# A change to a kernel

A Trainium2 kernel in Tile for eight cores. Each change is traced through the code before it is run; then its result is given, and at the end why.

## The inputs

From the reference program:

~~~python
D_MODEL = 2048
BATCH = 1
SEQ = 256
DEPTH = 2
N_A_LAYERS = DEPTH // 2
N_B_LAYERS = DEPTH - N_A_LAYERS
EPS = 1e-6
SSM_EXPAND = 2
D_INNER = SSM_EXPAND * D_MODEL
SSM_HEAD_DIM = 64
SSM_HEADS = D_INNER // SSM_HEAD_DIM
SSM_GROUPS = 8
SSM_HEADS_PER_GROUP = SSM_HEADS // SSM_GROUPS
D_STATE = 128
CONV_WIDTH = 4
SSD_CHUNK = 128
D_BC = SSM_GROUPS * D_STATE
D_XBC = D_INNER + 2 * D_BC
D_IN_PROJ = D_INNER + D_XBC + SSM_HEADS
ATT_HEAD_DIM = 128
ATT_HEADS = D_MODEL // ATT_HEAD_DIM
D_ATT = ATT_HEADS * ATT_HEAD_DIM
Q_BLOCK = 128
FFN_MULT_OF = 256
D_FF = -(-8 * D_MODEL // (3 * FFN_MULT_OF)) * FFN_MULT_OF
kernel_name = 'yoco_mamba2_fox_hybrid'
~~~

The reference program's inputs, by name, type and shape, before any split over the cores:

~~~text
x: bfloat16 [1, 256, 2048]
a_norm_w: bfloat16 [1, 2048]
a_in_proj: bfloat16 [1, 2048, 10304]
a_conv_w: bfloat16 [1, 4, 6144]
a_conv_b: bfloat16 [1, 6144]
a_dt_bias: bfloat16 [1, 64]
a_A_log: bfloat16 [1, 64]
a_D: bfloat16 [1, 64]
a_gnorm_w: bfloat16 [1, 4096]
a_out_proj: bfloat16 [1, 4096, 2048]
kv_norm_w: bfloat16 [2048]
w_kvf: bfloat16 [2048, 4112]
b_f: bfloat16 [16]
k_norm_w: bfloat16 [128]
b_norm_w: bfloat16 [1, 2048]
w_q: bfloat16 [1, 2048, 2048]
q_norm_w: bfloat16 [1, 128]
w_o: bfloat16 [1, 2048, 2048]
ffn_norm_w: bfloat16 [2, 2048]
w_gate_up: bfloat16 [2, 2048, 11264]
w_down: bfloat16 [2, 5632, 2048]
~~~

## The kernel

This version passes the check below. Parts that the changes do not touch are left out, as marked.

~~~python
import concourse.bass as bass
import concourse.tile as tile
from concourse import mybir
F32 = mybir.dt.float32
F16 = mybir.dt.float16
BF = mybir.dt.bfloat16
ACT = mybir.ActivationFunctionType
ALU = mybir.AluOpType
AX = mybir.AxisListType
G8 = [list(range(8))]
EPS = 1e-6
NSLOT = 13
WSLOT = 4224
AHEAD = 800000
CLOSE = 850000
def input_shard_spec():
    c = ("core_a", "core_b", "hbm")
    return {
        "a_out_proj": (None, c, None),
        "w_down": (None, c, None),
        "w_q": (None, None, c),
        "w_o": (None, c, None),
    }
def kernel(tc, ins, outs):
    nc = tc.nc
    V, S, T, Pq, SP = nc.vector, nc.scalar, nc.tensor, nc.gpsimd, nc.sync
    from contextlib import ExitStack
    with ExitStack() as es:
        es.enter_context(tc.manual_schedule())
        pool = lambda n, b, **k: es.enter_context(tc.tile_pool(name=n, bufs=b, **k))
        cst = pool("cst", 1)
# ... lines 32 to 40 left out
        def tt(shape, dt, name):
            return tmp.tile(shape, dt, name=name, tag=share.get(name, name))
        bank_order = [3, 0, 2, 4, 6, 1, 7]
        SMALL = 5
        nbank = [0]
        def acc(dt=F32, b=None):
            if b is None:
                b = bank_order[nbank[0] % 7]
                nbank[0] += 1
            return psb.tile([128, 512], dt, name="acc", tag=f"b{b}")
        big = acc
        mm = lambda out, l, r, st, sp: T.matmul(out, lhsT=l, rhs=r, start=st, stop=sp, skip_group_check=True)
        dz = cst.tile([128, 256], BF, name="dz")
        V.memset(dz[:], 0.0)
        dq = acc(F32, 1)
        def spin(n):
            for _ in range(n):
                mm(dq[:, 0:256], dz[:, 0:128], dz[:], True, True)
        spin(9)
        S.preload_act_table_set("natural_log_exp_and_others")
        vec = cst.tile([16, 128], BF, name="vec")
        vecb = cst.tile([42, 128], BF, name="vecb")
        cw = cst.tile([5, 768], BF, name="cw")
        rowv = cst.tile([1, 18], BF, name="rowv")
        dcb = cst.tile([128, 4], BF, name="dcb")
        r2 = lambda ap: ap.rearrange("(b c) -> b c", c=128)
        S.dma_start(out=vec[:], in_=r2(ins["a_norm_w"][0, :]))
        xt, xo = [], []
        for h in range(2):
            t = tt([128, 2048], BF, name=f"xt{h}")
            S.dma_start(out=t[:], in_=ins["x"][0, h * 128:(h + 1) * 128, :])
            xt.append(t)
        ones32 = cst.tile([128, 128], F32, name="ones32")
        V.memset(ones32[:], 1.0)
        I32 = cst.tile([128, 128], F32, name="I32")
        Pq.affine_select(I32[:], ones32[:], [[1, 128]], ALU.is_equal, 0.0, base=0, channel_multiplier=-1)
        Ibf = cst.tile([128, 128], BF, name="Ibf")
        V.tensor_copy(Ibf[:], I32[:])
        ps = nc.sync.partition_id()
        pa = nc.scalar.partition_id()
        pp = nc.gpsimd.partition_id()
        cwi, cbi = ins["a_conv_w"], ins["a_conv_b"]
        g2 = lambda ap: ap.rearrange("p (g c) -> p g c", g=2)
        Pq.dma_start(out=g2(cw[0:4, 512:768]), in_=g2(cwi[0, :, 4096:6144])[:, :, bass.ds(pp * 128, 128)])
        Pq.dma_start(out=cw[0:4, 0:512], in_=cwi[0, :, bass.ds(pp * 512, 512)])
        Pq.dma_start(out=g2(cw[4:5, 512:768]), in_=g2(cbi[0:1, 4096:6144])[:, :, bass.ds(pp * 128, 128)])
        Pq.dma_start(out=cw[4:5, 0:512], in_=cbi[0:1, bass.ds(pp * 512, 512)])
        for lo, n, src in ((0, 8, ins["a_dt_bias"][0:1, bass.ds(pp * 8, 8)]), (8, 8, ins["a_A_log"][0:1, bass.ds(pp * 8, 8)])):
            Pq.dma_start(out=rowv[:, lo:lo + n], in_=src)
        Pq.dma_start(out=rowv[:, 16:18], in_=ins["b_f"][bass.ds(pp * 2, 2)].unsqueeze(0))
        def late_loads():
            Pq.dma_start(out=vecb[0:4, :], in_=r2(ins["a_gnorm_w"][0, bass.ds(pp * 512, 512)]))
            for h in range(2):
                t = tt([128, 256], BF, name=f"xo{h}")
# ... lines 95 to 107 left out
        def wdma(out, in_, throttle=AHEAD):
# ... lines 109 to 112 left out
            if throttle:
                left = throttle - n
                for name, m in reversed(wdmas):
                    left -= m
                    if left < 0:
                        tc.add_manual_dep(i, name, mybir.DependencyInfo(mybir.DependencyClass.Sync, mybir.DependencyReason.DATA), reason="queue depth")
                        break
            wdmas.append((i.name, n))
        def wtile():
            return wp.tile([128, WSLOT], BF, name="w", tag="w")
        def load_cols(src, col, n=256, throttle=AHEAD, parts=None):
            t = wtile()[:, 0:16 * n].rearrange("p (k c) -> p k c", k=16)
            for i in range(4):
                for lo, sz, c in (parts or ((0, n, col),)):
                    wdma(t[:, 4 * i:4 * i + 4, lo:lo + sz], kp(src[i * 512:(i + 1) * 512, bass.ds(c, sz)]), throttle)
            return [t[:, i, :] for i in range(16)]
        ip = ins["a_in_proj"][0]
        wdtt = cst.tile([128, 16, 8], BF, name="wdt")
        wfb = cst.tile([128, 16, 2], BF, name="wfb")
# ... lines 132 to 135 left out
        wz = [load_cols(ip, ps * 512 + i * 256, 256, False) for i in range(2)]
        def load_rows(src, nfull, last, throttle=AHEAD):
            res = []
            n = nfull + (1 if last else 0)
# ... lines 140 to 151 left out
            return res
        def load_rows_k(src):
            t = wtile()[:, 0:4096].rearrange("p (k c) -> p k c", k=16)
            for i in range(4):
                wdma(t[:, 4 * i:4 * i + 4, :], kp(src[i * 512:(i + 1) * 512, :]))
            return [t[:, i, :] for i in range(16)]
        def load_gu(l, near):
            w = ins["w_gate_up"][l]
            ts = []
            for p, parts in enumerate((((0, 704, 0), (704, 64, 5632 + 640)), ((768, 640, 5632),))):
                for g in range(6):
# ... lines 163 to 166 left out
                    for lo, sz, off in parts:
                        if sz == 64:
                            wdma(ts[g][:, 0:n, lo:lo + sz], kp(w[rows, bass.ds(ps * 704 + off, sz)]), near[p])
                        else:
                            for i in range(n):
                                k = g * 3 + i
                                wdma(ts[g][:, i, lo:lo + sz], w[k * 128:k * 128 + 128, bass.ds(ps * 704 + off, sz)], near[p])
            return [ts[k // 3][:, k % 3, :] for k in range(16)]
        anw = cst.tile([128, 16], F32, name="anw")
        q = acc(BF, 2)
        T.transpose(q[:, 0:16], vec[:], Ibf[0:16, 0:16])
        V.tensor_copy(anw[:], q[:, 0:16])
        spin(8)
        def rsq(out, ss, n):
            w = out.shape[1]
            t = tt([128, 4], F32, name="rsqt")
            Pq.tensor_scalar(out=t[:, 0:w], in0=ss, scalar1=1.0 / n, scalar2=EPS, op0=ALU.mult, op1=ALU.add)
            Pq.tensor_tensor(out=out, in0=t[:, 0:w], in1=mhalf[:, 0:w], op=ALU.pow)
        def softplus_tail(x, w, nm):
            t = tt([128, 8], F32, name="sp_" + nm)
            V.scalar_tensor_tensor(out=t[:, 0:w], in0=x, scalar=-1.0, in1=x, op0=ALU.mult, op1=ALU.max)
            S.activation(t[:, 0:w], t[:, 0:w], ACT.Exp, scale=-1.0)
            S.activation(t[:, 0:w], t[:, 0:w], ACT.Ln, bias=1.0)
            return t[:, 0:w]
        def bcast_rows(rst, nm, half=None, b=SMALL):
            q = acc(F32, b)
            mm(q[:, 0:128], rst.to_broadcast([128, 128]), I32[:], True, True)
            t = tt([128, 128], F32, name="rb_" + nm)
            S.copy(t[:], q[:, 0:128])
            if half is None:
                return t
            t2 = tt([128, 128], F16, name="rh_" + nm)
            S.copy(t2[:], q[:, 0:128])
            return t, t2
        rcvA = [cst.tile([128, 2, 8, 128], F16, name=f"rcvA{h}") for h in range(2)]
        rcvG = [cst.tile([128, 8 * 129], F32, name=f"rcvG{h}") for h in range(2)]
        v16 = lambda lo, n, dt: [t[:, lo:lo + 8 * n].bitcast(dt).rearrange("p (r c) -> p r c", r=8) for t in rcvG]
        rcvB = list(zip(v16(0, 64, F16), v16(512, 65, F16)))
        r32B = [t[:, 512:1032].rearrange("p (r c) -> p r c", r=8) for t in rcvG]
        rcvD = v16(0, 128, BF)
        KB = [2 * r + b for b in range(2) for r in range(8)]
        hk = lambda h, k: rcvB[h][k % 2][:, k // 2, 0:128]
        resZ = cst.tile([128, 2048], F16, name="resZ")
        I2 = cst.tile([128, 128], F16, name="I2")
        hres = [cst.tile([128, 2, 128], F32, name=f"hres{h}") for h in range(2)]
        cc = es.enter_context(tc.collective(replica_groups=G8, shared_outs=[t[:] for t in rcvA + rcvG], sems=35))
        semi = iter(cc.sems)
        def partials_mm(w, rhs, bs=(None,) * 4, mid={}):
            bk = [acc(F32, b) for b in bs]
            for m in range(16):
                if m in mid:
                    mid[m]()
                c = (2 * (m % 8) + m // 8) * 128
                for k in range(len(w)):
                    mm(bk[m // 4][:, (m % 4) * 128:(m % 4 + 1) * 128], w[k][:, c:c + 128], rhs[k], k == 0, k == len(w) - 1)
            if 16 in mid:
                mid[16]()
            return bk
        class Send:
            def __init__(self, h, scale=1.0):
                self.h, self.scale = h, scale
                self.snd = tt([128, 2, 8, 128], F16, name=f"snd{h}")
            def evict(self, i, bank, eng, lo=0, hi=512):
                d = self.snd[:, i // 2, 4 * (i % 2):4 * (i % 2) + 4, :].rearrange("p a b -> p (a b)")[:, lo:hi]
                if eng is S:
                    S.activation(d, bank[:, lo:hi], ACT.Copy, scale=self.scale)
                else:
                    V.tensor_scalar(out=d, in0=bank[:, lo:hi], scalar1=self.scale, scalar2=None, op0=ALU.mult)
            def go(self, b):
                s, dst = next(semi), rcvA[self.h][:, b]
                inc = cc.remote_dma_broadcast_einops(dst, self.snd[:, b], remote_sem=s, rearrange="R p S f -> S p R f")
                cc.wait_inc(s, inc, acquire=[dst])
        def send(bk, h, engs=(V, S, V, S)):
            x = Send(h)
            for i in range(4):
                x.evict(i, bk[i], engs[i])
                if i % 2:
                    x.go(i // 2)
        def reduce(h, bs=(0, 1)):
            for b in bs:
                r = rcvA[h][:, b]
                t1 = tt([128, 4, 128], F16, name=f"t1_{h}")
                t2 = tt([128, 2, 128], F32, name=f"t2_{h}")
                V.tensor_tensor(out=t1[:], in0=r[:, 0:4, :], in1=r[:, 4:8, :], op=ALU.add)
                V.tensor_tensor(out=t2[:], in0=t1[:, 0:2, :], in1=t1[:, 2:4, :], op=ALU.add)
                V.tensor_tensor(out=t2[:, 0, :], in0=t2[:, 0, :], in1=t2[:, 1, :], op=ALU.add)
                V.tensor_tensor(out=hres[h][:, b, :], in0=hres[h][:, b, :], in1=t2[:, 0, :], op=ALU.add)
        rst = [None, None]
        def reduce_pe(h, q, b):
            for r in range(8):
                mm(q[:, b * 128:(b + 1) * 128], I16[:], rcvA[h][:, b, r, :], False, r == 7)
        class Gather:
            def __init__(self, h, nw, src=None):
                self.h, self.nw = h, nw
                self.pl = [tt([128, 64], F32, name=f"pl{h}a"), tt([128, 65], F32, name=f"pl{h}b")]
                self.sq = tt([128, 2, 128], BF, name=f"sq{h}")
                self.src, self.hr = src, hres[h][:].rearrange("p a b -> p (a b)")
            def part(self, b):
                c = slice(b * 128, (b + 1) * 128)
                sv = (self.hr if self.src is None else self.src)[:, c]
                pl = self.pl[b][:].bitcast(F16)[:, 0:128]
                if self.nw is None:
                    V.tensor_copy(pl, sv)
                else:
                    V.tensor_scalar(out=pl, in0=sv, scalar1=self.nw[:, b:b + 1], scalar2=None, op0=ALU.mult)
                S.activation(self.sq[:, b, :], sv, ACT.Square)
                if b == 0:
                    self.bcast(rcvB[self.h][0], pl)
            def bcast(self, dst, src):
                s = next(semi)
                inc = cc.remote_dma_broadcast_einops(dst, src, remote_sem=s, repeat="R p f -> S p R f")
                cc.wait_inc(s, inc, acquire=[dst])
            def go(self):
                q = acc(F32, SMALL)
                for b in range(2):
                    mm(q[:, 0:1], self.sq[:, b, :], onesb[:, 0:1], b == 0, b == 1)
                V.tensor_copy(self.pl[1][:, 64:65], q[:, 0:1])
                self.bcast(r32B[self.h], self.pl[1][:])
                if self.src is not None:
                    V.tensor_copy(self.hr, self.src[:, 0:256])
        def get_rst(h):
            rs = tt([128, 1], F32, name=f"rs{h}")
            r = tt([128, 1], F32, name=f"rst{h}")
            V.tensor_reduce(out=rs[:], in_=r32B[h][:, :, 64:65].rearrange("p r c -> p (r c)"), axis=AX.X, op=ALU.add)
            rsq(r[:], rs[:], 2048)
            rst[h] = r
        xT, xr, xch, xrb = [], [], [], []
        xss = []
        def x_sq(h):
            jk = tt([128, 2048], BF, name=f"jk{h}")
            ss = tt([128, 1], F32, name=f"xss{h}")
            S.activation(jk[:], xt[h][:], ACT.Square, accum_out=ss[:])
            xss.append(ss)
        def x_rstd(h):
            r = tt([128, 1], F32, name=f"xr{h}")
            rsq(r[:], xss[h][:], 2048)
            xr.append(r)
            xch.append(tt([128, 1], F32, name=f"xch{h}"))
        x_sq(0)
        for h in range(2):
            t = tt([128, 16, 128], F16, name=f"xT{h}")
            for j in range(4):
                q = acc(BF, (3, 4, 5, 6, 7, 2, 0, 1)[4 * h + j])
                for i in range(4):
                    T.transpose(q[:, i * 128:(i + 1) * 128], xt[h][:, (4 * j + i) * 128:(4 * j + i + 1) * 128], Ibf[:])
                if j != 3:
                    V.tensor_tensor(out=t[:, 4 * j:4 * j + 4, :], in0=q[:].rearrange("p (a b) -> p a b", a=4),
                                    in1=anw[:, 4 * j:4 * j + 4].unsqueeze(2).to_broadcast([128, 4, 128]), op=ALU.mult)
                else:
                    for i in range(4):
                        S.activation(t[:, 4 * j + i, :], q[:, i * 128:(i + 1) * 128], ACT.Copy, scale=anw[:, 4 * j + i:4 * j + i + 1])
            xT.append(t)
        x_sq(1)
        U32 = cst.tile([128, 128], F32, name="U32")
        Pq.affine_select(U32[:], ones32[:], [[1, 128]], ALU.is_ge, 0.0, base=0, channel_multiplier=-1)
        msk = cst.tile([128, 256], F32, name="msk")
        V.memset(msk[:], 0.0)
        Pq.affine_select(msk[:, 128:256], msk[:, 128:256], [[-1, 128]], ALU.is_ge, -1e30, base=0, channel_multiplier=1)
        mneg = cst.tile([128, 4, 128], BF, name="mneg")
        V.memset(mneg[:], -1e30)
        for i in range(4):
            Pq.affine_select(mneg[:, i, :], mneg[:, i, :], [[-1, 128]], ALU.is_gt, 0.0, base=0, channel_multiplier=1)
        I16 = cst.tile([128, 128], F16, name="I16")
        V.tensor_copy(I16[:], I32[:])
        V.tensor_scalar(out=I2[:], in0=I32[:], scalar1=2.0, scalar2=None, op0=ALU.mult)
        Pq.memset(resZ[:], 0.0)
        UO = cst.tile([128, 256], F16, name="UO")
        V.tensor_copy(UO[:, 0:128], U32[:])
        V.memset(UO[:, 128:256], 1.0)
        U16 = UO[:, 0:128]
        Uq = cst.tile([128, 128], F16, name="Uq")
        V.tensor_scalar(out=Uq[:], in0=U32[:], scalar1=0.25, scalar2=None, op0=ALU.mult)
        onesb = cst.tile([128, 128], BF, name="onesb")
        V.memset(onesb[:], 1.0)
        mhalf = cst.tile([128, 4], F32, name="mhalf")
        V.memset(mhalf[:], -0.5)
        epsc = cst.tile([128, 1], F32, name="epsc")
        V.memset(epsc[:], EPS)
# ... lines 345 to 347 left out
        cwT = cst.tile([128, 30], F32, name="cwT")
        bcp = [acc(F32, 3), acc(F32, 4)]
        cumq = acc(F32, 1)
        def bc_mm(ks):
            for k in ks:
                for h in range(2):
                    for j in range(2):
                        mm(bcp[h][:, j * 128:(j + 1) * 128], wbc[k][:, j * 128:(j + 1) * 128], xT[h][:, k, :], k == 0 and j == 0, k == 15)
        xsp = [acc(F32, 2), acc(F32, 0)]
        def xs_mm(c, ks):
            for k in ks:
                for h in range(2):
                    for j in range(2):
                        mm(xsp[c][:, h * 256 + j * 128:h * 256 + (j + 1) * 128], wxs[c][k][:, j * 128:(j + 1) * 128], xT[h][:, k, :], k == 0 and h == 0 and j == 0, k == 15)
# ... lines 362 to 366 left out
        dg = wtile()[:, 0:3840].rearrange("p (a b) -> p a b", a=30)
        def diag(lo, hi):
            for i in range(5 * lo, 5 * hi):
                V.tensor_scalar(out=dg[:, i, :], in0=Ibf[:], scalar1=cwT[:, i:i + 1], scalar2=None, op0=ALU.mult)
        diag(0, 2)
        for h in range(2):
            for k in range(16):
                mm(cumq[:, 400 + 8 * h:408 + 8 * h], xT[h][:, k, :], wdtt[:, k, :], h == 0 and k == 0, k == 15)
        bc = cst.tile([128, 18], F32, name="bc")
        q = acc(F32, 5)
        mm(q[:, 0:18], onesb[0:1, :], rowv[:], True, True)
        V.tensor_copy(bc[:], q[:, 0:18])
        dtb, bfv = bc[:, 0:8], bc[:, 16:18]
        aneg = cst.tile([128, 8], F32, name="aneg")
        S.activation(aneg[:], bc[:, 8:16], ACT.Exp)
        V.tensor_scalar(out=aneg[:], in0=aneg[:], scalar1=-1.0, scalar2=None, op0=ALU.mult)
        dcol = cst.tile([128, 4], F32, name="dcol")
        dD = cst.tile([128, 4, 128], F16, name="dD")
        def diag_d():
            V.tensor_scalar(out=dcol[:], in0=dcb[:], scalar1=0.5, scalar2=None, op0=ALU.mult)
            for j in range(4):
                V.tensor_scalar(out=dD[:, j, :], in0=I16[:], scalar1=dcol[:, j:j + 1], scalar2=None, op0=ALU.mult)
        dr = tt([128, 2, 8], F32, name="dtr")
        for h in range(2):
            V.scalar_tensor_tensor(out=dr[:, h, :], in0=cumq[:, 400 + 8 * h:408 + 8 * h], scalar=xr[h][:], in1=dtb, op0=ALU.mult, op1=ALU.add)
            xrb.append(bcast_rows(xr[h][:], f"x{h}", None, 6 + h))
        xn = [tt([128, 6, 132], F16, name=f"xn{h}") for h in range(2)]
        def xn_evict(h, src, j0, nb):
            t = xn[h]
            if h == 0:
                V.memset(t[:, j0:j0 + nb, 0:3], 0.0)
            else:
                V.tensor_copy(t[:, j0:j0 + nb, 0:3], xn[0][:, j0:j0 + nb, 128:131])
            V.tensor_tensor(out=t[:, j0:j0 + nb, 3:131], in0=src.rearrange("p (a b) -> p a b", a=nb),
                            in1=xrb[h][:].unsqueeze(1).to_broadcast([128, nb, 128]), op=ALU.mult)
        fl = lambda t: t[:].rearrange("p a b -> p (a b)")
        sp = tt([128, 16], F32, name="sp_d")
        V.scalar_tensor_tensor(out=sp[:], in0=fl(dr), scalar=-1.0, in1=fl(dr), op0=ALU.mult, op1=ALU.max)
        S.activation(sp[:], sp[:], ACT.Exp, scale=-1.0)
        S.activation(sp[:], sp[:], ACT.Ln, bias=1.0)
        for h in range(2):
            xn_evict(h, xsp[0][:, h * 256:(h + 1) * 256], 0, 2)
        dt2 = tt([128, 2, 8], F32, name="dt")
        V.scalar_tensor_tensor(out=fl(dt2), in0=fl(dr), scalar=0.0, in1=sp[:], op0=ALU.max, op1=ALU.add)
        av = tt([128, 2, 8], F32, name="av")
        V.tensor_tensor(out=av[:], in0=dt2[:], in1=aneg[:].unsqueeze(1).to_broadcast([128, 2, 8]), op=ALU.mult)
        ah = tt([128, 16], F16, name="ah")
        V.tensor_scalar(out=ah[:], in0=fl(av), scalar1=-60000.0, scalar2=None, op0=ALU.max)
        V.tensor_scalar(out=fl(dt2), in0=fl(dt2), scalar1=0.5, scalar2=None, op0=ALU.mult)
        V.tensor_scalar(out=xch[0][:], in0=xr[0][:], scalar1=0.5, scalar2=None, op0=ALU.mult)
        V.tensor_scalar(out=xch[1][:], in0=xr[1][:], scalar1=0.5, scalar2=None, op0=ALU.mult)
        diag(4, 6)
        xa = [tt([128, 6, 128], F16, name=f"xa{h}") for h in range(2)]
        def conv(h, j0, nb):
            c = acc(F32, 5 + h)
            for j in range(j0, j0 + nb):
                o = c[:, (j - j0) * 128:(j - j0 + 1) * 128]
                for i in range(4):
                    mm(o, dg[:, j * 5 + i, :], xn[h][:, j, i:i + 128], i == 0 and j == j0, False)
                mm(o, dg[:, j * 5 + 4, :], onesb[:], False, True)
            e = tt([128, 256], F32, name=f"et{h}")
            n = nb * 128
            S.activation(e[:, 0:n], c[:, 0:n], ACT.Tanh, scale=0.5)
            V.scalar_tensor_tensor(out=xa[h][:, j0:j0 + nb, :].rearrange("p a b -> p (a b)"), in0=e[:, 0:n], scalar=1.0, in1=c[:, 0:n], op0=ALU.add, op1=ALU.mult)
        ssd = [dict(), dict()]
        nac = tt([128, 16], F32, name="nac")
        ea = tt([128, 8], F32, name="ea")
        def cum():
            mm(cumq[:, 0:16], U16, ah[:], True, True)
            V.tensor_scalar(out=nac[:], in0=cumq[:, 0:16], scalar1=-1.0, scalar2=None, op0=ALU.mult)
            S.activation(ea[:], cumq[:, 8:16], ACT.Exp)
        def decay(h, banks):
            d = ssd[h]
            o = cumq[:, 128 + h * 128:256 + h * 128]
            mm(o, xa[h][:, 4, :], xa[h][:, 5, :], False, True)
            cbm = d["cbm"] = tt([128, 128], F16, name=f"cbm{h}")
            S.activation(cbm[:], o, ACT.Copy, scale=0.25)
            if h == 0:
                q = acc(F16, 4)
                T.transpose(q[:, 0:128], xa[0][:, 4, :], I16[:])
                Bt = d["Bt"] = tt([128, 128], F16, name="Bt")
                S.activation(Bt[:], q[:, 0:128], ACT.Copy, scale=0.5)
            dec = d["dec"] = tt([128, 8, 128], F16, name=f"dec{h}")
            for g in range(2):
                q = acc(F32, banks[g])
                mm(q[:], Ibf[:], mneg[:].rearrange("p a b -> p (a b)"), True, False)
                for k in range(4):
                    i = 8 * h + 4 * g + k
                    mm(q[:, k * 128:(k + 1) * 128], ah[:, i:i + 1].to_broadcast([128, 128]), U16, False, True)
                for k in range(4):
                    i = 8 * h + 4 * g + k
                    S.activation(dec[:, 4 * g + k, :], q[:, k * 128:(k + 1) * 128], ACT.Exp, bias=nac[:, i:i + 1])
        def decay_mul(h):
            d = ssd[h]
            if h == 0:
                w = d["w"] = tt([128, 8], F32, name="w0")
                V.tensor_copy(w[:], d["dec"][:, :, 127])
            V.tensor_tensor(out=d["dec"][:], in0=d["dec"][:], in1=d["cbm"][:].unsqueeze(1).to_broadcast([128, 8, 128]), op=ALU.mult)
        state16 = cst.tile([128, 512], F16, name="state16")
        b8 = lambda a: a.unsqueeze(2).to_broadcast([128, a.shape[1], 64])
        v8 = lambda a, n=8: a.rearrange("p (a b) -> p a b", a=n)
        xdt = [tt([128, 8, 64], F16, name=f"xdt{h}") for h in range(2)]
        def ssd_x(hs, c, b):
            q = acc(F16, b)
            for i, h in enumerate(hs):
                for j in range(2):
                    T.transpose(q[:, i * 256 + j * 128:i * 256 + (j + 1) * 128], xa[h][:, 2 * c + j, :], I16[:])
            for i, h in enumerate(hs):
                V.tensor_tensor(out=xdt[h][:, 4 * c:4 * c + 4, :], in0=v8(q[:, i * 256:i * 256 + 256], 4), in1=b8(dt2[:, h, 4 * c:4 * c + 4]), op=ALU.mult)
        xw = tt([128, 8, 64], F16, name="xw0")
        def ssd_w():
            Pq.tensor_tensor(out=xw[:], in0=xdt[0][:], in1=b8(ssd[0]["w"][:]), op=ALU.mult)
        def ssd_state():
            q = acc(F32, 4)
            mm(q[:], ssd[0]["Bt"][:], fl(xw), True, True)
            V.tensor_scalar(out=state16[:], in0=q[:], scalar1=0.5, scalar2=None, op0=ALU.mult)
# ... lines 483 to 497 left out
        def gate_z(h, z):
            d = ssd[h]
            e = tt([128, 512], F32, name=f"zt{h}")
            S.activation(e[:], z[:], ACT.Tanh, scale=xch[h][:])
            sz = d["sz"] = tt([128, 512], F32, name=f"sz{h}")
            V.scalar_tensor_tensor(out=sz[:], in0=e[:], scalar=1.0, in1=z[:], op0=ALU.add, op1=ALU.mult)
        def gate(h):
            d = ssd[h]
            y, sz = d["y2"], d["sz"]
            V.tensor_tensor(out=y, in0=d["yp"][:] if h == 0 else y, in1=sz[:], op=ALU.mult)
            ss = tt([128, 1], F32, name=f"yss{h}")
            r = d["yr"] = tt([128, 1], F32, name=f"yr{h}")
            S.activation(sz[:], y, ACT.Square, scale=xch[h][:], accum_out=ss[:])
            rsq(r[:], ss[:], 512)
        def gate_n(h):
            d = ssd[h]
            yn = d["yn"] = tt([128, 512], F16, name=f"yn{h}")
            V.tensor_scalar(out=yn[:], in0=d["y2"], scalar1=d["yr"][:], scalar2=xch[h][:], op0=ALU.mult, op1=ALU.mult)
        def gate_t(h, b):
            q = acc(F16, b)
            for j in range(4):
                T.transpose(q[:, j * 128:(j + 1) * 128], ssd[h]["yn"][:, j * 128:(j + 1) * 128], I16[:])
            yT = ssd[h]["yT"] = tt([128, 4, 128], F16, name=f"yT{h}")
            V.tensor_tensor(out=yT[:], in0=q[:].rearrange("p (a b) -> p a b", a=4), in1=gnw.unsqueeze(2).to_broadcast([128, 4, 128]), op=ALU.mult)
        zp = [None, None]
        def z_mm(h, ks):
            if zp[h] is None:
                zp[h] = acc(F32, (7, 2)[h])
            for k in ks:
                for c in range(2):
                    mm(zp[h][:, c * 256:(c + 1) * 256], xT[h][:, k, :], wz[c][k], k == 0 and c == 0, k == 15)
        wo = load_rows(ins["a_out_proj"][0], 4, 0, AHEAD)
        bc_mm(range(0, 6))
        conv(0, 0, 2)
        bc_mm(range(6, 10))
        conv(1, 0, 2)
        bc_mm(range(10, 16))
        for h in range(2):
            xn_evict(h, bcp[h][:, 0:256], 4, 2)
        diag(2, 4)
        cum()
        xs_mm(1, range(0, 5))
        conv(0, 4, 2)
        conv(1, 4, 2)
        xs_mm(1, range(5, 7))
        decay(0, (7, 3))
        xs_mm(1, range(7, 12))
        decay_mul(0)
        ssd_x((0, 1), 0, 3)
        xs_mm(1, range(12, 16))
        for h in range(2):
            xn_evict(h, xsp[1][:, h * 256:(h + 1) * 256], 2, 2)
# ... lines 550 to 567 left out
        prm = cst.tile([128, 42], F32, name="prm")
# ... lines 569 to 571 left out
        gnw = prm[:, 0:4]
        q = acc(BF, 3)
        for h in range(2):
            for b in range(2):
                T.transpose(q[:, h * 256 + b * 128:h * 256 + (b + 1) * 128], xo[h][:, b * 128:(b + 1) * 128], Ibf[:])
        for h in range(2):
            S.copy(hres[h][:], q[:, h * 256:(h + 1) * 256].rearrange("p (a b) -> p a b", a=2))
        knw, qnw = prm[:, 40:41], prm[:, 41:42]
        fnw0, fnw1, kvw, bnw = prm[:, 4:6], prm[:, 6:8], prm[:, 8:24], prm[:, 24:40]
# ... lines 581 to 586 left out
        gate_z(1, zp[1])
        gate(1)
        gate_n(1)
        bk = partials_mm(wo, [ssd[0]["yT"][:, k, :] for k in range(4)], (7, 3, 0, 5), {16: lambda: gate_t(1, 6)})
        send(bk, 0, (S,) * 4)
        rq = acc(F32, 7)
        mm(rq[:, 0:256], I32[:], hres[0][:].rearrange("p a b -> p (a b)"), True, False)
        ga = Gather(0, fnw0, rq)
        bk = partials_mm(wo, [ssd[1]["yT"][:, k, :] for k in range(4)], (2, 4, 6, 1),
                         {4: lambda: (reduce_pe(0, rq, 0), ga.part(0)), 8: lambda: (reduce_pe(0, rq, 1), ga.part(1)), 12: ga.go})
        send(bk, 1)
        wd = load_rows(ins["w_down"][0], 5, 64, AHEAD)
        class Ffn:
            def __init__(self, h, wg, wd):
                self.h, self.wg, self.wd = h, wg, wd
                self.b = [None] * 4
            def blk(self, i, bs=(0, 1)):
                bi, j, lo = ([(0, j, j * 128) for j in range(4)] + [(1, 0, 512), (1, 1, 640), (1, 2, 1280)]
                             + [(2 + j // 2, j % 2, 768 + j * 128) for j in range(4)])[i]
                if j == 0 and bs[0] == 0:
                    self.b[bi] = acc()
                out = self.b[bi][:, j * 128:(j + 1) * 128]
                for k in KB:
                    if k % 2 in bs:
                        mm(out, self.wg[k][:, lo:lo + 128], hk(self.h, k), k == 0 and j == 0, k == 15)
            def scale_a(self):
                get_rst(self.h)
            def scale_b(self):
                self.rb, self.rh = bcast_rows(rst[self.h][:], f"f{self.h}", True)
            def act_g(self):
                h = self.h
                b0 = self.b[0]
                g = tt([128, 4, 128], F32, name=f"gg{h}")
                t = tt([128, 4, 128], F32, name=f"gt{h}")
                gs = self.gs = tt([128, 4, 128], F16, name=f"gs{h}")
                V.tensor_tensor(out=g[:], in0=b0[:].rearrange("p (a b) -> p a b", a=4), in1=self.rb[:].unsqueeze(1).to_broadcast([128, 4, 128]), op=ALU.mult)
                S.activation(t[:], g[:], ACT.Tanh, scale=0.5)
                V.scalar_tensor_tensor(out=gs[:], in0=t[:], scalar=1.0, in1=g[:], op0=ALU.add, op1=ALU.mult)
                V.tensor_tensor(out=gs[:], in0=gs[:], in1=self.rh[:].unsqueeze(1).to_broadcast([128, 4, 128]), op=ALU.mult)
            def act_u(self, i):
                sl = slice(2 * i, 2 * i + 2)
                V.tensor_tensor(out=self.act[:, sl, :], in0=self.b[2 + i][:, 0:256].rearrange("p (a b) -> p a b", a=2), in1=self.gs[:, sl, :], op=ALU.mult)
            def act_r(self):
                h = self.h
                act = self.act = tt([128, 6, 128], F16, name=f"act{h}")
                gb = tt([128, 3, 128], F32, name=f"gb{h}")
                eb = tt([128, 2, 128], F32, name=f"eb{h}")
                u5 = tt([64, 128], F32, name=f"u5{h}")
                V.tensor_tensor(out=gb[:], in0=self.b[1][:, 0:384].rearrange("p (a b) -> p a b", a=3), in1=self.rb[:].unsqueeze(1).to_broadcast([128, 3, 128]), op=ALU.mult)
                S.activation(eb[:], gb[:, 0:2, :], ACT.Tanh, scale=0.5)
                V.tensor_copy(u5[:], gb[64:128, 1, :])
                V.scalar_tensor_tensor(out=eb[:], in0=eb[:], scalar=1.0, in1=gb[:, 0:2, :], op0=ALU.add, op1=ALU.mult)
                V.tensor_tensor(out=act[:, 4, :], in0=eb[:, 0, :], in1=gb[:, 2, :], op=ALU.mult)
                V.memset(act[64:128, 5, :], 0.0)
                V.tensor_tensor(out=act[0:64, 5, :], in0=eb[0:64, 1, :], in1=u5[:], op=ALU.mult)
            def down_part(self, b, j, ks):
                for k in ks:
                    for m in range(4 * j, 4 * j + 4):
                        c = 2 * (m % 8) + m // 8
                        mm(b[:, (m % 4) * 128:(m % 4 + 1) * 128], self.wd[k][:, c * 128:(c + 1) * 128], self.act[:, k, :], k == 4 and m == 4 * j, k == 3)
            def down(self, x, engs, mid={}):
                bk = [acc(), acc()]
# ... lines 649 to 659 left out
            def down_cols(self, b, c, lo, hi):
                for i, k in enumerate((4, 5, 0, 1, 2, 3)):
                    mm(b[:, lo:hi], self.act[:, k, :], self.wd[k][:, c + lo:c + hi], i == 0 and lo == 0, i == 5)
        class Attn:
            def __init__(self, h, wk, wq, wv, wo):
                self.h, self.wk, self.wq, self.wv, self.wo = h, wk, wq, wv, wo
            def proj(self, b, w, bs):
                b = acc() if bs[0] == 0 else b
                for k in KB:
                    if k % 2 in bs:
                        mm(b[:, 0:w[k].shape[1]], hk(self.h, k), w[k], k == 0, k == 15)
                return b
            kf = q = v = None
            def k_mm(self, bs=(0, 1)):
                self.kf = self.proj(self.kf, self.wk, bs)
            def q_mm(self, bs=(0, 1)):
                self.q = self.proj(self.q, self.wq, bs)
            def v_mm(self, bs=(0, 1)):
                self.v = self.proj(self.v, self.wv, bs)
            def rstd(self):
                if self.h == 0:
                    S.preload_act_table_set("natural_log_exp_and_others")
                get_rst(self.h)
            def square(self, i, src):
                if i == 0:
                    self.ss = tt([128, 4], F32, name=f"qss{self.h}")
                    self.jk = tt([128, 128], BF, name=f"qjk{self.h}")
                for j in (i, i + 1):
                    S.activation(self.jk[:], src[:, (j - i) * 128:(j - i + 1) * 128], ACT.Square, scale=rst[self.h][:], accum_out=self.ss[:, j:j + 1])
# ... lines 689 to 705 left out
            def norm_f(self):
                V.tensor_tensor(out=self.f[:], in0=self.f[:], in1=self.t[:], op=ALU.add)
                V.tensor_scalar(out=nh[self.h][:], in0=self.f[:], scalar1=60000.0, scalar2=None, op0=ALU.min)
            def ev_v(self):
                S.activation(vt[self.h][:], self.v[:, 0:256], ACT.Copy, scale=rst[self.h][:])
            def tr_qk(self):
                h = self.h
                q = acc(F16, SMALL)
                for i in range(4):
                    T.transpose(q[:, i * 128:(i + 1) * 128], self.qk[:, i, :], I16[:])
                self.qT = tt([128, 2, 128], F16, name=f"qT{h}")
                q4 = q[:].rearrange("p (a b) -> p a b", a=4)
                V.tensor_scalar(out=kT[:, :, h * 128:(h + 1) * 128], in0=q4[:, 0:2, :], scalar1=knw, scalar2=None, op0=ALU.mult)
                V.tensor_scalar(out=self.qT[:], in0=q4[:, 2:4, :], scalar1=qnw, scalar2=128 ** -0.5, op0=ALU.mult, op1=ALU.mult)
# ... lines 720 to 740 left out
            def tr_p(self):
                q = acc(F16, SMALL)
                pT = self.pT = tt([128, 4, 128], F16, name=f"pT{self.h}")
                nb = self.h + 1
                for d in range(2):
                    for j in range(nb):
                        i = d * nb + j
                        T.transpose(q[:, i * 128:(i + 1) * 128], self.pn[:, d, j * 128:(j + 1) * 128], I16[:])
                V.tensor_copy(pT[:, 0:2 * nb, :].rearrange("p a b -> p (a b)"), q[:, 0:2 * nb * 128])
            def pv(self):
                nb = self.h + 1
                q = acc(F32, SMALL)
                for d in range(2):
                    for j in range(nb):
                        mm(q[:, d * 128:(d + 1) * 128], vt[j][:, d * 128:(d + 1) * 128], self.pT[:, d * nb + j, :], j == 0, j == nb - 1)
                self.oT = tt([128, 2, 128], F16, name=f"oT{self.h}")
                S.copy(self.oT[:].rearrange("p a b -> p (a b)"), q[:, 0:256])
            def out(self, mid={}):
                self.bk = partials_mm(self.wo, [self.oT[:, d, :] for d in range(2)], mid=mid)
        vt = [cst.tile([128, 256], F16, name=f"vt{h}") for h in range(2)]
        kT = cst.tile([128, 2, 256], F16, name="kT")
        nh = [cst.tile([128, 2], F16, name=f"nh{h}") for h in range(2)]
# ... lines 763 to 771 left out
        def scaled(w, nw, ks, eng):
            for k in ks:
                if eng is S:
                    S.activation(w[k].bitcast(F16), w[k], ACT.Copy, scale=nw[:, k:k + 1])
                else:
                    V.tensor_scalar(out=w[k].bitcast(F16), in0=w[k], scalar1=nw[:, k:k + 1], scalar2=None, op0=ALU.mult)
        F = Ffn(0, wg, wd)
# ... lines 779 to 796 left out
        G = Ffn(1, wg, wd)
# ... lines 798 to 800 left out
        F.act_u(0)
        F.blk(9)
        F.blk(10)
        F.act_u(1)
        G.blk(0)
        G.scale_b()
        scaled(wk, kvw, range(16), V)
        V.tensor_tensor(out=wkt[:, :, 256:258].bitcast(F16), in0=wfb[:], in1=kvw.unsqueeze(2).to_broadcast([128, 16, 2]), op=ALU.mult)
        x = Send(0, 0.5)
        F.down(x, (S,) * 4)
        ga = Gather(0, None)
        scaled(wq, bnw, range(4), S)
        reduce(0, (0,))
        ga.part(0)
        scaled(wq, bnw, range(4, 8), S)
        G.blk(1)
        G.blk(2)
        reduce(0, (1,))
        ga.part(1)
        scaled(wq, bnw, range(8, 16), V)
        for i in range(3, 6):
            G.blk(i)
# ... lines 823 to 830 left out
        A = Attn(0, wk, wq, wv, wao)
# ... lines 832 to 844 left out
        wg1 = load_gu(1, (CLOSE, CLOSE))
        wd1 = load_rows(ins["w_down"][1], 5, 64, AHEAD)
        x = Send(1, 0.5)
        G.down(x, (S,) * 4, {0: A.tr_qk, 2: A.logits})
        A.v_mm()
        A.ev_v()
        rq = acc()
        A.tr_p()
        mm(rq[:, 0:256], I32[:], hres[1][:].rearrange("p a b -> p (a b)"), True, False)
        A.pv()
        reduce_pe(1, rq, 0)
        ga = Gather(1, None, rq)
        ga.part(0)
        def last():
            reduce_pe(1, rq, 1)
            ga.part(1)
        A.out({8: last, 14: ga.go})
        send(A.bk, 0, (S, S, S, V))
        B = Attn(1, wk, wq, wv, wao)
# ... lines 864 to 881 left out
        F = Ffn(0, wg1, wd1)
# ... lines 883 to 916 left out
        G = Ffn(1, wg1, wd1)
# ... lines 918 to 920 left out
        G.scale_b()
        G.blk(2)
        G.blk(3)
        reduce(0)
        G.act_g()
        pv = nc.vector.partition_id()
        q = acc()
        for b in range(2):
            mm(q[:, b * 128:(b + 1) * 128], hres[1][:, b, :], I32[:], b == 0, True)
        V.tensor_copy(resZ[:, bass.ds(pv * 256, 256)], q[:, 0:256])
        for i in range(4, 7):
            G.blk(i)
        G.act_r()
        poA = tt([128, 256], BF, name="poA")
        q = acc()
        for b in range(2):
            mm(q[:, b * 128:(b + 1) * 128], hres[0][:, b, :], I32[:], b == 0, True)
        V.tensor_copy(poA[:], q[:, 0:256])
        s = next(semi)
        inc = cc.remote_dma_broadcast_einops(rcvD[0], poA[:], remote_sem=s, repeat="R p f -> S p R f")
        cc.wait_inc(s, inc, acquire=[rcvD[0]])
        G.blk(7)
        G.blk(8)
# ... lines 944 to 949 left out
        q8 = lambda t: t[:].rearrange("p a b c -> p (a b c)").rearrange("p (j r c) -> p j r c", j=4, r=8)
        sB, rA = q8(snd), q8(rcvA[1])
        rD = rcvD[1].rearrange("p r c -> p (r c)").rearrange("p (j r c) -> p j r c", j=4, r=8)
        o4 = outs[0][0, 128:256, :].rearrange("t (j r c) -> t j r c", r=8, j=4)
        def evict(j, b, eng, lo, hi):
            d = sB[:, j].rearrange("p r c -> p (r c)")[:, lo:hi]
            if eng is S:
                S.activation(d, b[:, lo:hi], ACT.Copy, scale=0.5)
            else:
                V.scalar_tensor_tensor(out=d, in0=b[:, lo:hi], scalar=0.5, in1=resZ[:, j * 512 + lo:j * 512 + hi], op0=ALU.mult, op1=ALU.add)
        def go(j):
            s = next(semi)
            inc = cc.remote_dma_broadcast_einops(rA[:, j], sB[:, j], remote_sem=s, rearrange="R p S f -> S p R f")
            cc.wait_inc(s, inc, acquire=[rA[:, j]])
        po = [tt([128, 64], BF, name=f"poB{j}") for j in range(4)]
        def fin(j, eng):
            q = acc()
            for r in range(8):
                mm(q[:, 0:64], I16[:], rA[:, j, r, :], r == 0, r == 7)
            if eng is S:
                S.copy(po[j][:], q[:, 0:64])
            else:
                V.tensor_copy(po[j][:], q[:, 0:64])
        def out(j):
            s = next(semi)
            inc = cc.remote_dma_broadcast_einops(rD[:, j], po[j][:], remote_sem=s, repeat="R p f -> S p R f")
            cc.wait_inc(s, inc, acquire=[rD[:, j]])
            SP.dma_start(out=o4[:, j], in_=rD[:, j])
# ... lines 978 to 1000 left out
~~~

## The check

Each version is built for the chip and then run in the instruction-level simulator with its race detector on. The run must end, and the outputs must be finite and agree with the reference within bounds. A version can fail by a data race, a semaphore race, a deadlock, NaN or inf, wrong values, a read of memory that it has not written, or a refusal by the build. The simulator fills memory that was never written with NaN and refuses most reads of bytes that still belong to an earlier tile. Tile gives a tile its slot at its first write; tiles of one tag take their slots in the order in which the code first writes them, while other ready work may be reordered; a deadlock over slots is found when the kernel is built.

## Change 1, to the kernel above

~~~diff
--- before.py
+++ after.py
@@ -68,7 +68,9 @@
         xt, xo = [], []
         for h in range(2):
             t = tt([128, 2048], BF, name=f"xt{h}")
-            S.dma_start(out=t[:], in_=ins["x"][0, h * 128:(h + 1) * 128, :])
+            for c in range(2):
+                c = slice(c * 1024, (c + 1) * 1024)
+                S.dma_start(out=t[:, c], in_=ins["x"][0, h * 128:(h + 1) * 128, c])
             xt.append(t)
         ones32 = cst.tile([128, 128], F32, name="ones32")
         V.memset(ones32[:], 1.0)
@@ -188,16 +190,12 @@
             S.activation(t[:, 0:w], t[:, 0:w], ACT.Exp, scale=-1.0)
             S.activation(t[:, 0:w], t[:, 0:w], ACT.Ln, bias=1.0)
             return t[:, 0:w]
-        def bcast_rows(rst, nm, half=None, b=SMALL):
+        def bcast_rows(r16, nm, b=SMALL):
             q = acc(F32, b)
-            mm(q[:, 0:128], rst.to_broadcast([128, 128]), I32[:], True, True)
-            t = tt([128, 128], F32, name="rb_" + nm)
+            mm(q[:, 0:128], r16.to_broadcast([128, 128]), I16[:], True, True)
+            t = tt([128, 128], F16, name="rb_" + nm)
             S.copy(t[:], q[:, 0:128])
-            if half is None:
-                return t
-            t2 = tt([128, 128], F16, name="rh_" + nm)
-            S.copy(t2[:], q[:, 0:128])
-            return t, t2
+            return t
         rcvA = [cst.tile([128, 2, 8, 128], F16, name=f"rcvA{h}") for h in range(2)]
         rcvG = [cst.tile([128, 8 * 129], F32, name=f"rcvG{h}") for h in range(2)]
         v16 = lambda lo, n, dt: [t[:, lo:lo + 8 * n].bitcast(dt).rearrange("p (r c) -> p r c", r=8) for t in rcvG]
@@ -254,7 +252,7 @@
         rst = [None, None]
         def reduce_pe(h, q, b):
             for r in range(8):
-                mm(q[:, b * 128:(b + 1) * 128], I16[:], rcvA[h][:, b, r, :], False, r == 7)
+                mm(q[:, b * 128:(b + 1) * 128], I16[:], rcvA[h][:, b, r, :], b == 0 and r == 0, r == 7)
         class Gather:
             def __init__(self, h, nw, src=None):
                 self.h, self.nw = h, nw
@@ -263,7 +261,9 @@
                 self.src, self.hr = src, hres[h][:].rearrange("p a b -> p (a b)")
             def part(self, b):
                 c = slice(b * 128, (b + 1) * 128)
-                sv = (self.hr if self.src is None else self.src)[:, c]
+                sv = self.hr[:, c]
+                if self.src is not None:
+                    V.tensor_tensor(out=sv, in0=self.src[:, c], in1=sv, op=ALU.add)
                 pl = self.pl[b][:].bitcast(F16)[:, 0:128]
                 if self.nw is None:
                     V.tensor_copy(pl, sv)
@@ -282,11 +282,9 @@
                     mm(q[:, 0:1], self.sq[:, b, :], onesb[:, 0:1], b == 0, b == 1)
                 V.tensor_copy(self.pl[1][:, 64:65], q[:, 0:1])
                 self.bcast(r32B[self.h], self.pl[1][:])
-                if self.src is not None:
-                    V.tensor_copy(self.hr, self.src[:, 0:256])
-        def get_rst(h):
+        def get_rst(h, dt=F32):
             rs = tt([128, 1], F32, name=f"rs{h}")
-            r = tt([128, 1], F32, name=f"rst{h}")
+            r = tt([128, 1], dt, name=f"rst{h}_{dt}")
             V.tensor_reduce(out=rs[:], in_=r32B[h][:, :, 64:65].rearrange("p r c -> p (r c)"), axis=AX.X, op=ALU.add)
             rsq(r[:], rs[:], 2048)
             rst[h] = r
@@ -302,40 +300,33 @@
             rsq(r[:], xss[h][:], 2048)
             xr.append(r)
             xch.append(tt([128, 1], F32, name=f"xch{h}"))
-        x_sq(0)
         for h in range(2):
             t = tt([128, 16, 128], F16, name=f"xT{h}")
             for j in range(4):
                 q = acc(BF, (3, 4, 5, 6, 7, 2, 0, 1)[4 * h + j])
                 for i in range(4):
                     T.transpose(q[:, i * 128:(i + 1) * 128], xt[h][:, (4 * j + i) * 128:(4 * j + i + 1) * 128], Ibf[:])
-                if j != 3:
+                if j % 2 == 0 or (h, j) == (1, 3):
                     V.tensor_tensor(out=t[:, 4 * j:4 * j + 4, :], in0=q[:].rearrange("p (a b) -> p a b", a=4),
                                     in1=anw[:, 4 * j:4 * j + 4].unsqueeze(2).to_broadcast([128, 4, 128]), op=ALU.mult)
                 else:
                     for i in range(4):
                         S.activation(t[:, 4 * j + i, :], q[:, i * 128:(i + 1) * 128], ACT.Copy, scale=anw[:, 4 * j + i:4 * j + i + 1])
             xT.append(t)
+        x_sq(0)
         x_sq(1)
         U32 = cst.tile([128, 128], F32, name="U32")
         Pq.affine_select(U32[:], ones32[:], [[1, 128]], ALU.is_ge, 0.0, base=0, channel_multiplier=-1)
         msk = cst.tile([128, 256], F32, name="msk")
         V.memset(msk[:], 0.0)
         Pq.affine_select(msk[:, 128:256], msk[:, 128:256], [[-1, 128]], ALU.is_ge, -1e30, base=0, channel_multiplier=1)
-        mneg = cst.tile([128, 4, 128], BF, name="mneg")
-        V.memset(mneg[:], -1e30)
-        for i in range(4):
-            Pq.affine_select(mneg[:, i, :], mneg[:, i, :], [[-1, 128]], ALU.is_gt, 0.0, base=0, channel_multiplier=1)
         I16 = cst.tile([128, 128], F16, name="I16")
         V.tensor_copy(I16[:], I32[:])
         V.tensor_scalar(out=I2[:], in0=I32[:], scalar1=2.0, scalar2=None, op0=ALU.mult)
-        Pq.memset(resZ[:], 0.0)
         UO = cst.tile([128, 256], F16, name="UO")
         V.tensor_copy(UO[:, 0:128], U32[:])
         V.memset(UO[:, 128:256], 1.0)
         U16 = UO[:, 0:128]
-        Uq = cst.tile([128, 128], F16, name="Uq")
-        V.tensor_scalar(out=Uq[:], in0=U32[:], scalar1=0.25, scalar2=None, op0=ALU.mult)
         onesb = cst.tile([128, 128], BF, name="onesb")
         V.memset(onesb[:], 1.0)
         mhalf = cst.tile([128, 4], F32, name="mhalf")
@@ -386,10 +377,13 @@
             V.tensor_scalar(out=dcol[:], in0=dcb[:], scalar1=0.5, scalar2=None, op0=ALU.mult)
             for j in range(4):
                 V.tensor_scalar(out=dD[:, j, :], in0=I16[:], scalar1=dcol[:, j:j + 1], scalar2=None, op0=ALU.mult)
+        xr16 = [tt([128, 1], F16, name=f"xrh{h}") for h in range(2)]
+        for h in range(2):
+            V.tensor_copy(xr16[h][:], xr[h][:])
         dr = tt([128, 2, 8], F32, name="dtr")
         for h in range(2):
             V.scalar_tensor_tensor(out=dr[:, h, :], in0=cumq[:, 400 + 8 * h:408 + 8 * h], scalar=xr[h][:], in1=dtb, op0=ALU.mult, op1=ALU.add)
-            xrb.append(bcast_rows(xr[h][:], f"x{h}", None, 6 + h))
+            xrb.append(bcast_rows(xr16[h][:], f"x{h}", 6 + h))
         xn = [tt([128, 6, 132], F16, name=f"xn{h}") for h in range(2)]
         def xn_evict(h, src, j0, nb):
             t = xn[h]
@@ -416,6 +410,7 @@
         V.tensor_scalar(out=xch[0][:], in0=xr[0][:], scalar1=0.5, scalar2=None, op0=ALU.mult)
         V.tensor_scalar(out=xch[1][:], in0=xr[1][:], scalar1=0.5, scalar2=None, op0=ALU.mult)
         diag(4, 6)
+        diag(2, 4)
         xa = [tt([128, 6, 128], F16, name=f"xa{h}") for h in range(2)]
         def conv(h, j0, nb):
             c = acc(F32, 5 + h)
@@ -449,13 +444,14 @@
             dec = d["dec"] = tt([128, 8, 128], F16, name=f"dec{h}")
             for g in range(2):
                 q = acc(F32, banks[g])
-                mm(q[:], Ibf[:], mneg[:].rearrange("p a b -> p (a b)"), True, False)
                 for k in range(4):
                     i = 8 * h + 4 * g + k
-                    mm(q[:, k * 128:(k + 1) * 128], ah[:, i:i + 1].to_broadcast([128, 128]), U16, False, True)
+                    mm(q[:, k * 128:(k + 1) * 128], ah[:, i:i + 1].to_broadcast([128, 128]), U16, k == 0, True)
                 for k in range(4):
                     i = 8 * h + 4 * g + k
                     S.activation(dec[:, 4 * g + k, :], q[:, k * 128:(k + 1) * 128], ACT.Exp, bias=nac[:, i:i + 1])
+                dg4 = dec[:, 4 * g:4 * g + 4, :]
+                Pq.affine_select(dg4, dg4, [[0, 4], [1, 128]], ALU.is_ge, 0.0, base=0, channel_multiplier=-1)
         def decay_mul(h):
             d = ssd[h]
             if h == 0:
@@ -534,12 +530,11 @@
         bc_mm(range(10, 16))
         for h in range(2):
             xn_evict(h, bcp[h][:, 0:256], 4, 2)
-        diag(2, 4)
         cum()
-        xs_mm(1, range(0, 5))
+        xs_mm(1, range(0, 4))
         conv(0, 4, 2)
         conv(1, 4, 2)
-        xs_mm(1, range(5, 7))
+        xs_mm(1, range(4, 7))
         decay(0, (7, 3))
         xs_mm(1, range(7, 12))
         decay_mul(0)
@@ -590,7 +585,6 @@
         bk = partials_mm(wo, [ssd[0]["yT"][:, k, :] for k in range(4)], (7, 3, 0, 5), {16: lambda: gate_t(1, 6)})
         send(bk, 0, (S,) * 4)
         rq = acc(F32, 7)
-        mm(rq[:, 0:256], I32[:], hres[0][:].rearrange("p a b -> p (a b)"), True, False)
         ga = Gather(0, fnw0, rq)
         bk = partials_mm(wo, [ssd[1]["yT"][:, k, :] for k in range(4)], (2, 4, 6, 1),
                          {4: lambda: (reduce_pe(0, rq, 0), ga.part(0)), 8: lambda: (reduce_pe(0, rq, 1), ga.part(1)), 12: ga.go})
@@ -610,9 +604,9 @@
                     if k % 2 in bs:
                         mm(out, self.wg[k][:, lo:lo + 128], hk(self.h, k), k == 0 and j == 0, k == 15)
             def scale_a(self):
-                get_rst(self.h)
+                get_rst(self.h, F16)
             def scale_b(self):
-                self.rb, self.rh = bcast_rows(rst[self.h][:], f"f{self.h}", True)
+                self.rb = bcast_rows(rst[self.h][:], f"f{self.h}")
             def act_g(self):
                 h = self.h
                 b0 = self.b[0]
@@ -622,7 +616,7 @@
                 V.tensor_tensor(out=g[:], in0=b0[:].rearrange("p (a b) -> p a b", a=4), in1=self.rb[:].unsqueeze(1).to_broadcast([128, 4, 128]), op=ALU.mult)
                 S.activation(t[:], g[:], ACT.Tanh, scale=0.5)
                 V.scalar_tensor_tensor(out=gs[:], in0=t[:], scalar=1.0, in1=g[:], op0=ALU.add, op1=ALU.mult)
-                V.tensor_tensor(out=gs[:], in0=gs[:], in1=self.rh[:].unsqueeze(1).to_broadcast([128, 4, 128]), op=ALU.mult)
+                V.tensor_tensor(out=gs[:], in0=gs[:], in1=self.rb[:].unsqueeze(1).to_broadcast([128, 4, 128]), op=ALU.mult)
             def act_u(self, i):
                 sl = slice(2 * i, 2 * i + 2)
                 V.tensor_tensor(out=self.act[:, sl, :], in0=self.b[2 + i][:, 0:256].rearrange("p (a b) -> p a b", a=2), in1=self.gs[:, sl, :], op=ALU.mult)
@@ -804,6 +798,7 @@
         F.act_u(1)
         G.blk(0)
         G.scale_b()
+        G.blk(1)
         scaled(wk, kvw, range(16), V)
         V.tensor_tensor(out=wkt[:, :, 256:258].bitcast(F16), in0=wfb[:], in1=kvw.unsqueeze(2).to_broadcast([128, 16, 2]), op=ALU.mult)
         x = Send(0, 0.5)
@@ -813,7 +808,6 @@
         reduce(0, (0,))
         ga.part(0)
         scaled(wq, bnw, range(4, 8), S)
-        G.blk(1)
         G.blk(2)
         reduce(0, (1,))
         ga.part(1)
@@ -850,7 +844,6 @@
         A.ev_v()
         rq = acc()
         A.tr_p()
-        mm(rq[:, 0:256], I32[:], hres[1][:].rearrange("p a b -> p (a b)"), True, False)
         A.pv()
         reduce_pe(1, rq, 0)
         ga = Gather(1, None, rq)
@@ -924,17 +917,22 @@
         reduce(0)
         G.act_g()
         pv = nc.vector.partition_id()
-        q = acc()
+        V.memset(resZ[:], 0.0)
+        h16 = tt([128, 2, 128], F16, name="h16")
+        V.tensor_copy(h16[:], hres[1][:])
+        q = acc(F16)
         for b in range(2):
-            mm(q[:, b * 128:(b + 1) * 128], hres[1][:, b, :], I32[:], b == 0, True)
+            T.transpose(q[:, b * 128:(b + 1) * 128], h16[:, b, :], I16[:])
         V.tensor_copy(resZ[:, bass.ds(pv * 256, 256)], q[:, 0:256])
         for i in range(4, 7):
             G.blk(i)
         G.act_r()
         poA = tt([128, 256], BF, name="poA")
-        q = acc()
+        hb = tt([128, 2, 128], BF, name="hb")
+        V.tensor_copy(hb[:], hres[0][:])
+        q = acc(BF)
         for b in range(2):
-            mm(q[:, b * 128:(b + 1) * 128], hres[0][:, b, :], I32[:], b == 0, True)
+            T.transpose(q[:, b * 128:(b + 1) * 128], hb[:, b, :], Ibf[:])
         V.tensor_copy(poA[:], q[:, 0:256])
         s = next(semi)
         inc = cc.remote_dma_broadcast_einops(rcvD[0], poA[:], remote_sem=s, repeat="R p f -> S p R f")
~~~

### Trace

1. The diff, hunk by hunk.
 - xt loads: two 1024-column DMAs per half.
 - `bcast_rows`: fp16 operand against `I16`, one fp16 tile `rb_`; `rh_` is gone.
 - `reduce_pe`: start flag now `b == 0 and r == 0`.
 - `Gather.part`: adds `src` into `hres` in place; the copy in `go` is gone.
 - `get_rst`: dtype argument, new tile name.
 - `x_sq(0)` moved behind the transposes; evictions split anew between VectorE and ScalarE.
 - `mneg`, `Uq` and the early `resZ` memset removed.
 - `xr16` added; `diag(2, 4)` earlier; `xs_mm(1, ...)` cut at 4 instead of 5.
 - `decay`: the mask matmul is replaced by an `affine_select` after the Exp.
 - Two residual matmuls into `rq` removed.
 - Ffn uses the F16 rst; `act_g` uses `rb` twice.
 - `G.blk(1)` moved earlier.
 - Tail: `resZ` memset on VectorE, `h16` and `hb` tiles, two transposes instead of fp32 matmuls.

2. xt loads. c=0 gives slice(0,1024), c=1 gives slice(1024,2048); the inner name `c` is rebound, but the loop iterator is unaffected. Transposes j=0,1 read columns 0..1023 and j=2,3 the rest, so all 2048 columns have a writer.

3. `bcast_rows`. Is `I16` written before the first call? `V.tensor_copy(I16[:], I32[:])` stands well above the `xrb.append` loop. `xr16[h]` is copied from `xr[h]` just before use. The product is ones-like: out[p,j] = sum_k r[k]·I[k,j] = r[j], with both operands fp16. The call passes `6 + h` as the third argument, now `b`, so banks 6 and 7 remain in use. Rstd values near 1 fit fp16 with error about 2^-11. Readers `xn_evict`, `act_g` and `act_r` take it as a VectorE input beside at most one PSUM tensor, which is legal.

4. `get_rst`. Ffn asks for F16, Attn for F32; names `rst0_<dt>` differ, so one tag does not mix dtypes. Does Attn pick up an fp16 `rst`? `Attn.rstd` calls `get_rst(self.h)` itself and refills `rst[h]` with F32 before `square` and `ev_v`. The F16 output of the GpSimd `pow` is an elementwise SBUF write, not an accumulation.

5. `reduce_pe` with `rq`. Trip b=0, r=0: start True clears the bank's bits and overwrites columns 0..127. r=1..7 add. Trip b=1, r=0: start False on columns 128..255, whose bits were just cleared, so it overwrites; r=1..7 add. The Trainium skill's PSUM page states exactly this, first_mm clearing bits for the whole 2 KiB bank and not data. Could stale bits from bank 7's earlier user survive? No, b=0 always precedes b=1 in the printed calls (mid 4 then 8; `reduce_pe(1, rq, 0)` then `last`). `part(0)` reads columns 0..127 before b=1 writes the same bank; the Tile dependency keeps the VectorE read and PE write apart.

6. `Gather.part`. `sv = self.hr[:, c]`, then sv = src + sv: the residual that the removed matmul added is added once here. Part 0 touches columns 0..127, part 1 128..255, each once. `pl` and the Square then read the sum. No double count, since the residual matmuls into `rq` are gone; the closing `tensor_copy(self.hr, ...)` was removed too. Should an unprinted caller still preload `rq` with hres, the start flag at b=0 would discard that value, and the sum would be unchanged.

7. `x_sq(0)`. `xss` still receives h=0 then h=1. `rsq` needs `mhalf`, set below both. Eviction cover: h=0 has j=0,2 on VectorE and 1,3 on ScalarE; h=1 has 0,2,3 on VectorE and 1 on ScalarE. All 16 columns of each `xT` are written.

8. Removed names. `mneg` has no remaining printed reader. `Uq` has none printed either; `ssd_y` is left out, so its use cannot be seen. In the printed lines `resZ` is read only by the late `evict`.

9. `diag` and `xs_mm`. `diag(2,4)` writes dg 10..19 before `conv(.., 2, 2)` needs them, from `cwT`, whose eviction is in left-out lines; neighbouring `diag(4,6)` reads the same tile at that point. `xs_mm` ranges 0..3, 4..6, 7..11, 12..15 cover 16 once each.

10. `decay` mask. k=0 starts and clears the bank; k=1..3 find clear bits in their own 128 columns and overwrite. Result: cum_j broadcast over p, and `bias=nac` subtracts cum_p. `affine_select` keeps j − p ≥ 0; the old mask hit p − j > 0. The same triangle. The pattern [0,4],[1,128] matches the 4×128 view, and the operand is SBUF, which GpSimd may use.

11. Range in `decay`. For j < p the exponent cum_j − cum_p is positive, since a is negative. Above about 11.1 an fp16 `dec` element overflows, so inf is possible in the masked triangle, where -1e30 used to give 0. Does it reach anything? The select on the same tile precedes `decay_mul`, and it replaces rather than multiplies, so inf becomes 0.0. The `w` copy takes column 127, where j ≥ p always holds. Thus no inf enters `cbm` products or matmuls. What remains is whether a transient inf itself counts; the printed check speaks of the outputs being finite.

12. Ffn and order. `act_g` forms (tanh+1)·g·rb, with rb fp16 where rh was fp16 before. `G.blk(1)` has j=1, so it allocates no bank; it writes columns 128..255 of the bank opened by `G.blk(0)`. Its weights and `hk(1,k)` are already read by blk(0). The rotation of `acc()` is unchanged. No wait is removed.

13. Tail. `V.memset(resZ)` and the dynamic copy are both on VectorE with a Tile dependency between them. `h16` is fp16, `q` fp16 and `I16` fp16; `hb`, `q` and `Ibf` are all bf16, so each transpose writes its input dtype. Two 128-column outputs have even runs on 4-byte boundaries, which the PSUM page requires for correct placement. `h16` is copied from `hres[1]` and `hb` from `hres[0]` after `reduce(0)`. `resZ` and `poA` were already 16-bit, so precision barely changes. New bytes are 1024 per partition, against 1280 freed by `mneg` and `Uq`.

14. Weighing. No certain fault follows from the printed lines. The riskiest new access is the Exp write of unmasked `dec`, closed by `Pq.affine_select(dg4, dg4, ...)` before any consumer; if the version fails, a transient inf there is the likeliest cause, with an unseen reader of a removed name behind it. A pass is expected.

Verdict before the run: it passes the check (chance of passing: 69 in 100).

### Result

The version produced NaN or inf.

~~~text
concourse.bass_interp.WorkerFailure: Worker process crashed during simulation: 1 (exit code 1), 2 (exit code 1), 3 (exit code 1), 4 (exit code 1), 5 (exit code 1), 6 (exit code 1), 7 (exit code 1), 8 (exit code 1)
Worker 1 raised bass_rust.NonfiniteError: dt.float32@acc_679_set:[[512, 128], [1, 128]]_acted has 3 nonfinite elements, 0.018310546875%
(The other workers' errors are in this exception's `raised`, and on stderr.)
~~~

## Trying a fix

Step 11 of the trace found this. Worker 1's float32 `acc_679` read, 128 partitions by 128 columns with row step 512, fits one `decay` Exp slice, and 3/16384 is its 0.0183 percent. The repair must bound the exponent before Exp; `affine_select` comes too late.

~~~diff
--- before.py
+++ after.py
@@ -450,5 +450,7 @@
                 for k in range(4):
                     i = 8 * h + 4 * g + k
-                    S.activation(dec[:, 4 * g + k, :], q[:, k * 128:(k + 1) * 128], ACT.Exp, bias=nac[:, i:i + 1])
+                    o = q[:, k * 128:(k + 1) * 128]
+                    V.tensor_scalar(out=o, in0=o, scalar1=nac[:, i:i + 1], scalar2=0.0, op0=ALU.add, op1=ALU.min)
+                    S.activation(dec[:, 4 * g + k, :], o, ACT.Exp)
                 dg4 = dec[:, 4 * g:4 * g + 4, :]
                 Pq.affine_select(dg4, dg4, [[0, 4], [1, 128]], ALU.is_ge, 0.0, base=0, channel_multiplier=-1)
~~~

With the exponent capped at 0, Exp gives at most 1, and kept elements have exponents at or below 0 already, so they stay as they were. The select still zeroes the rest. Sixteen fp32 in-place PSUM operations take no SBUF and follow the printed order. The remaining risk is a later fault that the early stop hid, such as fp16 precision or the new tail transposes. A pass is likely. Chance of passing: 86 in 100.

The patched version passed the check.

The pass confirms that an unbounded exponent in `decay` was the fault; whether the fp32 or the fp16 limit was passed stays open, and the patched version was not run on a chip. The patch cures the fault and keeps every part of the change. It gives up the direct step from matmul to Exp, since VectorE now writes each slice in between. The count of sixteen takes in the `decay` call for h=1, which lies in left-out lines.

## Why change 1 failed

The deciding rule comes from the message and the two runs: an activation's own result (`_acted`) is checked, whatever overwrites it later. Before the change, `mneg` protected these lines: its matmul added -1e30 where j < p, so Exp gave 0 there. The patched version bounds the same elements with `ALU.min` against 0.0, and the select still makes them 0.

On a chip the printed select replaces the inf by 0.0 before `decay_mul` or any matmul reads it, and column 127 is unmasked, so only the checker objects (not run).

The trace in hindsight. Step 11 reached the right place and let it go. It left open whether the transient inf counts, with "the printed check speaks of the outputs being finite". The same paragraph of the check also lists "NaN or inf" among the ways to fail, without limiting it to the outputs.

The step also put no bound on the exponent. The printed code gives a warning: `ah` is clamped only at -60000.0, cum sums up to 128 such terms, and nothing holds down cum_j − cum_p for j < p once `mneg` is gone.

Step 14 named this as the riskiest access but counted the select as closing it. Step 10's equality of the two triangles holds for the final values; it does not cover what Exp emits in between, which is what the patched version bounds.

To carry over. When a mask is moved from before an Exp to after it, make sure that the exponent stays in range over the masked elements too, by a bound where the inputs do not give one. An activation's result that is overwritten later can still fail the check.
